# A change to a kernel

A Trainium2 kernel in Tile. Each change is traced through the code before it is run; then its result is given, and at the end why.

## The inputs

From the reference program:

~~~python
D_MODEL = 1024
BATCH = 1
SEQ = 256
DEPTH = 2
HEAD_DIM = 64
A_HEADS = 6
A_WIDTH = A_HEADS * HEAD_DIM
B_Q_HEADS = 6
B_KV_HEADS = 2
B_WIDTH = B_Q_HEADS * HEAD_DIM
B_KV_WIDTH = B_KV_HEADS * HEAD_DIM
C_HEADS = 4
C_WIDTH = C_HEADS * HEAD_DIM
D_MIX = A_WIDTH + B_WIDTH + C_WIDTH
IN_SPLITS = (3 * A_WIDTH, A_WIDTH, 2 * A_HEADS, 2 * A_HEADS,
             B_WIDTH, B_KV_WIDTH, B_KV_WIDTH,
             2 * C_WIDTH, C_WIDTH, C_WIDTH, C_WIDTH)
D_IN = sum(IN_SPLITS)
CONV_K = 5
GDN_CHUNK = 64
HGRN_CHUNK = 64
Q_BLOCK = 128
GRID_W = 64
ROPE_AXIS_DIM = HEAD_DIM // 2
ROPE_THETA = 10000.0
MEM_TOKENS = 256
X_HEADS = 4
X_HEAD_DIM = D_MODEL // X_HEADS
D_FF = 2816
N_EXPERTS = 8
TOP_K = 2
D_FF_EXPERT = 3584
MOE_BLOCK = 128
N_DENSE = (DEPTH + 1) // 2
N_MOE = DEPTH // 2
DN_ALPHA = (2 * DEPTH) ** 0.25
DN_BETA = (8 * DEPTH) ** -0.25
LN_EPS = 1e-5
RMS_EPS = 1e-6
kernel_name = 'hybrid_parallel_heads_deepnorm_encoder'
~~~

The reference program's inputs, by name, type and shape:

~~~text
x: float32 [1, 256, 1024]
mem: float32 [1, 256, 1024]
w_in: float32 [2, 1024, 3480]
conv_w: float32 [2, 5, 1152]
gdn_a_log: float32 [2, 2, 6]
gdn_dt_bias: float32 [2, 2, 6]
gdn_norm_w: float32 [2, 64]
q_norm_w: float32 [2, 64]
k_norm_w: float32 [2, 64]
hgrn_lb_logits: float32 [2, 256]
hgrn_norm_w: float32 [2, 64]
w_out: float32 [2, 1024, 1024]
ln1_g: float32 [2, 1024]
ln1_b: float32 [2, 1024]
xq: float32 [2, 1024, 1024]
xk: float32 [2, 1024, 1024]
xv: float32 [2, 1024, 1024]
xo: float32 [2, 1024, 1024]
ln2_g: float32 [2, 1024]
ln2_b: float32 [2, 1024]
ffn_wg: float32 [1, 1024, 2816]
ffn_wu: float32 [1, 1024, 2816]
ffn_wd: float32 [1, 2816, 1024]
moe_router: float32 [1, 1024, 8]
moe_wg: float32 [1, 8, 1024, 3584]
moe_wu: float32 [1, 8, 1024, 3584]
moe_wd: float32 [1, 8, 3584, 1024]
ln3_g: float32 [2, 1024]
ln3_b: float32 [2, 1024]
~~~

## The kernel

This version passes the check below. Parts that the changes do not touch are left out, as marked.

~~~python
import math
from collections import defaultdict
from contextlib import ExitStack, contextmanager
import numpy as np
import concourse.bass as bass
import concourse.tile as tile
from concourse import mybir
from concourse._compat import with_exitstack
F32 = mybir.dt.float32
F32R = mybir.dt.float32r
I32 = mybir.dt.int32
U32 = mybir.dt.uint32
AF = mybir.ActivationFunctionType
OP = mybir.AluOpType
AX = mybir.AxisListType
PSUM = bass.MemoryType.PSUM
P = 128
D = 1024
KT = D // P
S = 256
NH = S // P
L = 2
HD = 64
AH, AW = 6, 384
CH, CW = 4, 256
D_IN = 3480
D_FF = 2816
NE = 8
# ... lines 29 to 41 left out
NX = 1
HSB = 1
# ... lines 44 to 57 left out
HALF = P // 2
LEVELS = (16, 8, 4, 2, 1)
def _constants():
# ... lines 61 to 64 left out
    parts = {}
# ... lines 66 to 72 left out
    parts["iotas"] = np.tile(p[None, :], (P, 1))
    e = np.arange(NE)
    parts["lower"] = np.tile((e[None, :] < e[:, None])[None], (P, 1, 1))
# ... lines 76 to 107 left out
        parts[k] = parts.pop(k)
    cols, where = [], {}
    at = 0
# ... lines 111 to 116 left out
def _tiles():
# ... lines 118 to 121 left out
    def down(i, n):
        return [(i, k, 2, 0, D) for k in range(0, n // P, 2)]
# ... lines 124 to 142 left out
    for name, tiles in _tiles().items():
        at = 0
# ... lines 145 to 149 left out
def tile_encoder(ctx: ExitStack, tc: tile.TileContext, a: dict, out: bass.AP, cw: dict):
    nc = tc.nc
    V, A, G, T, SY = nc.vector, nc.scalar, nc.gpsimd, nc.tensor, nc.sync
# ... lines 153 to 155 left out
    psa = ctx.enter_context(tc.tile_pool(name="psa", bufs=3, space=PSUM))
    psf = ctx.enter_context(tc.tile_pool(name="psf", bufs=1, space=PSUM))
    psb = ctx.enter_context(tc.tile_pool(name="psb", bufs=4, space=PSUM))
# ... lines 159 to 161 left out
    turn = [0]
    pbank = lambda name: bank(psb, "pb", name)
    qbank = lambda name: bank(psa, "pa", name)
    fbank = lambda name: bank(psf, "pf", name)
    def abank(name):
        turn[0] = (turn[0] + 1) % 4
        return bank(psa, "pa", name) if turn[0] else bank(psf, "pf", name)
    ln_end, gate, pieces = [], [-GATED], [PM]
    raws, parts, halves, last_load = [], [], [], []
# ... lines 171 to 175 left out
    def weights(name, bufs=2, side="left", ring=parts):
        with tc.tile_pool(name="W" + name, bufs=bufs, side=side, reuse_waits="tile") as pool:
# ... lines 178 to 182 left out
    cmx = cst.enter_context(tc.tile_pool(name="cmx", bufs=1, reuse_waits="tile"))
# ... lines 184 to 189 left out
    ident = small("ident")
# ... lines 191 to 194 left out
    before = small("before")
# ... lines 196 to 213 left out
    rows = cmx.tile([P, L, 280], F32, name="rows")
# ... lines 215 to 254 left out
    def in_turn(i):
        e = i.ins.engine
        if e in pinned:
            tc.add_manual_dep(i.ins, pinned[e].ins.name, mybir.DependencyInfo(
                mybir.DependencyClass.NoSync, mybir.DependencyReason.DATA), reason="in_turn")
        pinned[e] = i
    def wload(name, i, k0, n0, c0, n1, late=(), whole=None):
        n = n0 * n1
        W = rotate(parts)
        raw = rotate(raws).tile([P, 2048], F32, name="wr")
        at = where[name, i, k0, n0, c0, n1]
# ... lines 266 to 272 left out
        with ExitStack() as es:
# ... lines 274 to 277 left out
            if whole and whole[0] is not None:
                es.enter_context(tc.If(whole[0]))
            for s in (slice(j, j + c) for j in range(0, n, c)):
                act_i = A.activation(h[:, s], raw[:, s], AF.Copy)
                if whole:
                    in_turn(act_i)
                s0, s1 = s.start, s.stop
                if s0 < g:
                    m = slice(s0, min(s1, g))
                    dve_i = V.tensor_sub(l[:, m], raw[:, m], R_(h[:, m]))
                    if whole:
                        in_turn(dve_i)
# ... lines 290 to 293 left out
        return (v(h), v(l), v(raw)) if whole is not None else (v(h), v(l))
    def wload_halves(name, i, k0, n0, c0, n1, cols):
        n = n0 * n1
        raw = rotate(raws).tile([P, 2048], F32, name="wr")
        at = where[name, i, k0, n0, c0, n1]
        SY.dma_start(raw[:, :n], a[name][at:at + P * n].rearrange("(p n) -> p n", p=P))
        raw = raw[:, :n].rearrange("p (a b) -> p a b", a=n0)
        for j in range(2):
            W = halves[0]
            src = raw[:, :, j * n1 // 2:(j + 1) * n1 // 2] if cols else raw[:, j * n0 // 2:(j + 1) * n0 // 2]
            m = n0 if cols else n0 // 2
            h, l = (W.tile([P, 1024], F32R, name=t)[:, :n // 2].rearrange("p (a b) -> p a b", a=m) for t in ("hh", "hl"))
            A.activation(h, src, AF.Copy)
# ... lines 307 to 309 left out
    def run(steps):
        for _ in steps:
            pass
    def together(*parts):
        done = [0.0] * len(parts)
        live = list(range(len(parts)))
        while live:
            i = min(live, key=lambda i: done[i])
            try:
                done[i] = next(parts[i])
            except StopIteration:
                live.remove(i)
    def later(gen, n):
        while True:
            with tc.high_priority(offset=-n):
                i = next(gen, None)
            if i is None:
# ... lines 327 to 332 left out
    def proj_feat_steps(name, i, c0, ncol, xh, xl, evac, bank_=None):
        for c in range(0, ncol, 256):
# ... lines 335 to 339 left out
            for f in range(w // P):
                if small:
                    wh, wl = next(small)
                ps = (bank_ or pbank)("ps_f")
# ... lines 344 to 350 left out
    def proj_tok_steps(name, i, c0, w, xh, xl, evac, banks=None):
        pss = [b("ps_t") for b in banks or (pbank, pbank)]
# ... lines 353 to 366 left out
    def evac_split(h, l, ps):
        return A.activation(h, ps, AF.Copy), V.tensor_sub(l, ps, R_(h))
    def rms_rstd(dst, ss, n, bias=None):
        A.activation(dst, ss, AF.Ln, bias=eps_b, scale=1.0 / n)
        A.activation(dst, dst, AF.Exp, scale=-0.5, bias=z_b if bias is None else bias)
    def slots(pool, tag, size, bufs):
        def g(name, dims, dt=F32):
# ... lines 374 to 379 left out
            return t.rearrange(f"p ({' '.join(names)}) -> p {' '.join(names)}",
                               **{k: v for k, v in zip(names[1:], dims[1:])})
        return g
    def log_sig(dst, src):
        A.activation(dst, src, AF.Exp, scale=-1.0)
        A.activation(dst, dst, AF.Ln, bias=1.0)
    def sigm(dst, src):
        log_sig(dst, src)
        A.activation(dst, dst, AF.Exp, scale=-1.0)
    def mixer(l, xh, xl, kctx):
        wi = ("w_in", l)
        with tc.tile_pool(name=f"mx{l}", bufs=1, reuse_waits="tile") as M, ExitStack() as mctx:
# ... lines 392 to 399 left out
            def ev_conv(f, ps):
# ... lines 401 to 405 left out
                A.activation(cpad[:, 2:S + 2], ps, AF.Copy)
                cv = cwt[:, l, f]
                V.tensor_scalar(qs(f), cpad[:, 0:S], cv[:, 0:1], None, op0=OP.mult)
                for t in range(1, 5):
                    V.scalar_tensor_tensor(qs(f), cpad[:, t:t + S], cv[:, t:t + 1], qs(f),
                                           op0=OP.mult, op1=OP.add)
# ... lines 412 to 428 left out
            def products(w, f0):
                pk = [bank(psa, "pa", w)[:, :AW].rearrange("p (t f i) -> p t f i", t=NH, f=3) for _ in range(2)]
                for hf in range(NH):
                    for h in range(AH):
                        e, f = h % 2, h // 2
                        r = slice(e * 64, e * 64 + 64)
                        for c in range(2):
                            o = slice(c * 64, c * 64 + 64)
                            ts = slice(hf * P + c * 64, hf * P + c * 64 + 64)
                            T.matmul(pk[e][o, hf, f, :], qkv[1][r, f, ts], qkv[f0 // 3][r, f, ts], start=True, stop=True)
                return pk
            def A1():
# ... lines 441 to 444 left out
                V.tensor_add(dt[:, 0], bd[:, :, 12:24], rows[:, l, None, 12:24].to_broadcast([P, NH, 12]))
                V.scalar_tensor_tensor(dt[:, 1], dt[:, 0], -1.0, dt[:, 0], op0=OP.mult, op1=OP.max)
                A.activation(dt[:, 1], dt[:, 1], AF.Exp, scale=-1.0)
                A.activation(dt[:, 2], dt[:, 1], AF.Ln, bias=1.0)
                V.scalar_tensor_tensor(dt[:, 0], dt[:, 0], 0.0, dt[:, 2], op0=OP.max, op1=OP.add)
# ... lines 450 to 466 left out
                pk = products("ps_kk", 3)
# ... lines 468 to 472 left out
                for n, ch in enumerate(chains):
# ... lines 474 to 483 left out
                    for q in range(4):
# ... lines 485 to 488 left out
                        else:
                            A.activation(o, i, AF.Copy)
                V.transpose(f2(rt), f2(rb))
                V.tensor_scalar(wm, rt, -1.0, None, op0=OP.mult)
# ... lines 493 to 500 left out
            def A1c(LT, wm):
# ... lines 502 to 509 left out
                for n, ch in enumerate(chains):
                    one, two = (U, Tt) if ch[1] == 0 else (Tt, U)
                    A.activation(one[ch], wb[:, :, n * 6:n * 6 + 6].rearrange("p j h -> p h j"), AF.Copy)
                    V.transpose(fl(two[ch]), fl(one[ch]))
                Ys = small_t("rb")
                for ch in chains:
# ... lines 516 to 518 left out
                    for q in range(4):
                        r = slice(q * 32, q * 32 + 32)
                        A.activation(u64[r, :, (q % 2) * 32:(q % 2) * 32 + 32], U[ch][r], AF.Copy)
# ... lines 522 to 524 left out
                    for c in range(2):
# ... lines 526 to 529 left out
                        A.activation(Y[t], ps1[t], AF.Copy)
                        for h in range(AH):
                            T.matmul(ps2[s, h, :], Y[t, h, :], U[ch][t, h, :], start=True, stop=True)
                        V.tensor_scalar(u64[s, :, cs], ps2[s], -1.0, None, op0=OP.mult)
                    U64[ch] = u64
                return U64
            def A1b(beta, ld, DB):
                unit(0, 2)
                unit(2, 1)
                pq = products("ps_kq", 0)
# ... lines 540 to 543 left out
                for w in range(2):
                    for hf in range(NH):
                        ps = bank(psa, "pa", "ps_kv")
                        for f in range(3):
                            T.transpose(ps[:, f * P:(f + 1) * P], qkv[1 + w][:, f, hf * P:(hf + 1) * P], ident)
                        A.activation(kv[w][hf], ps[:, :AW].rearrange("p (h d) -> p h d", h=AH), AF.Copy)
# ... lines 550 to 572 left out
            def A2(k_t, v_t, beta, ef, cdp, fb, AT, U64, col_b):
# ... lines 574 to 578 left out
                for hf in range(NH):
                    for d in range(2):
# ... lines 581 to 589 left out
                        A.activation(uv, ps, AF.Copy)
# ... lines 591 to 597 left out
                        for c in range(2):
# ... lines 599 to 606 left out
                            A.activation(wt[:, :, c, :], ps, AF.Copy)
# ... lines 608 to 638 left out
                for hf in range(NH):
# ... lines 640 to 673 left out
                    for f in range(3):
                        T.transpose(ps[:, f * P:(f + 1) * P], oa[:, 2 * f:2 * f + 2].rearrange("p h d -> p (h d)"), ident)
                    o = (slice(None), slice(0, 3), slice(hf * P, hf * P + P))
                    evac_split(mh[o], ml[o], ps[:, :AW].rearrange("p (f t) -> p f t", f=3))
            zs = [g_("zs", (AH, HD)) for _ in range(NH)]
            bd = M.tile([P, NH, 24], F32, name="bd")
            def ev_z(hf, ps):
# ... lines 681 to 683 left out
                G.tensor_mul(zs[hf], zs[hf], rows[:, l, None, 24:88].to_broadcast([P, AH, HD]))
# ... lines 685 to 698 left out
            A.activation(bdT[0:24], pb[0:24, :S], AF.Copy)
            pb = bank(psb, "pb", "ps_bt")[:, :NH * 24].rearrange("p (h c) -> p h c", h=NH)
            for hf in range(NH):
                T.transpose(pb[:, hf], bdT[0:24, hf * P:hf * P + P], ident[0:24, 0:24])
            A.activation(bd, pb, AF.Copy)
# ... lines 704 to 711 left out
            def ev_q(f, ps):
                sgm = g2("sgm", (S,))
                sigm(sgm, ps)
                V.scalar_tensor_tensor(qc[:, f], sgm, 0.125, ps, op0=OP.mult, op1=OP.mult)
# ... lines 716 to 718 left out
            def ev_c0(hf, ps):
                A.activation(vb[:, hf].rearrange("p h d -> p (h d)"), ps[:, 0:128], AF.Copy)
                log_sig(sg[hf][:, 0], ps[:, 128:384])
            def ev_c1(hf, ps):
                log_sig(sg[hf][:, 1], ps[:, 0:256])
                A.activation(ci[:, hf], ps[:, 256:512], AF.Copy)
# ... lines 725 to 731 left out
            halves.append(hst.enter_context(tc.tile_pool(name=f"wh{l}", bufs=2, side="right", reuse_waits="tile")))
# ... lines 733 to 735 left out
            def fill():
                yield from proj_tok_steps(*wi, 3 * AW, AW, xh, xl, ev_z, (qbank, fbank))
                yield from proj_tok_steps(
                    *wi, 1560, 512, xh, xl,
                    lambda hf, ps: A.activation(qk[hf], ps.rearrange("p (h d) -> p h d", h=8), AF.Copy), (qbank, fbank))
# ... lines 741 to 753 left out
            ME = (wst if l == L - 1 else kctx).enter_context(
                tc.tile_pool(name=f"me{l}", bufs=1, side="right", reuse_waits="tile"))
# ... lines 756 to 759 left out
            def more():
# ... lines 761 to 764 left out
            together(A2(*a2), mixer_b(l, M, g2, qk, vb, mh, ml), more())
            rest = lambda: run(memory_v(l, 1, *mem, vx, (qbank, qbank)))
        return mh, ml, kx, vx, rest, ME
    def memory(parts):
        mr = rotate(raws).tile([P, 2048], F32, name="wr").rearrange("p (k t) -> p k t", k=KT)
        SY.dma_start(mr, a["memT"].rearrange("(k p) t -> p k t", p=P))
        for k0 in (0, 4):
            evac_split(*(t[:, k0:k0 + 4] for t in (*parts, mr)))
        return parts
    def memory_k(l, memh, meml, kx):
        n = 0
        for _ in proj_feat_steps("xk", l, 0, D, memh, meml, lambda f, ps: A.activation(kx[:, f], ps, AF.Copy), fbank):
            n += 1
            yield n / 64
    def memory_v(l, c, memh, meml, vx, banks=None):
        n = 0
        for _ in proj_tok_steps("xv", l, c * 512, 512, memh, meml,
                                lambda hf, ps: A.activation(vx[:, hf, c * 512:c * 512 + 512], ps, AF.Copy), banks):
            n += 1
            yield n / 16
    def head_norm(M, o, nh, gate, tag):
# ... lines 786 to 788 left out
        V.tensor_reduce(ss[:, 0], sq, axis=AX.X, op=OP.add)
# ... lines 790 to 792 left out
    def softmax_rows(M, ps, n, scale, pt):
        st = M.tile([P, 3, n], F32, name="sm", bufs=3)
        V.tensor_reduce(st[:, 0], ps, axis=AX.X, op=OP.max)
        V.tensor_scalar(st[:, 0], st[:, 0], -scale, None, op0=OP.mult)
        for i in range(n):
            A.activation(pt[:, i], ps[:, i], AF.Exp, scale=scale, bias=st[:, 0, i:i + 1], accum_out=st[:, 1, i:i + 1])
        V.reciprocal(st[:, 2], st[:, 1])
        for i in range(n):
            V.tensor_scalar(pt[:, i], pt[:, i], st[:, 2, i:i + 1], None, op0=OP.mult)
    def mixer_b(l, M, g_, qk, vb, mh, ml):
        qkT = [M.tile([P, 2, S], F32, name="qkT", bufs=2) for _ in range(2)]
        for hf in range(NH):
# ... lines 805 to 808 left out
            V.tensor_reduce(ss[:, 0], rt, axis=AX.X, op=OP.add)
            rms_rstd(ss[:, 1], ss[:, 0], HD)
            V.tensor_mul(q, q, ss[:, 1, :, None].to_broadcast([P, 8, HD]))
            G.tensor_mul(q[:, 0:6], q[:, 0:6], rows[:, l, None, 88:152].to_broadcast([P, 6, HD]))
            G.tensor_mul(q[:, 6:8], q[:, 6:8], rows[:, l, None, 152:216].to_broadcast([P, 2, HD]))
# ... lines 814 to 826 left out
            for f in range(4):
                T.transpose(ps[:, f], rt[:, 2 * f:2 * f + 2].rearrange("p h d -> p (h d)"), ident)
            for i in range(2):
                A.activation(qkT[i][:, :, hf * P:hf * P + P], ps[:, 2 * i:2 * i + 2], AF.Copy)
        for t in range(3):
            for e in range(2):
# ... lines 833 to 839 left out
                pt = g_("pt", (2, S))
                softmax_rows(M, ps, 2, 0.125, pt)
                pp = bank(psb, "pb", "ps_PT").rearrange("p (k q) -> p k q", k=2)
                for hf in range(NH):
                    for k in range(2):
                        T.transpose(pp[:, k, hf * P:hf * P + P], pt[:, hf, k * P:k * P + P], ident)
                A.activation(PT, pp, AF.Copy)
# ... lines 847 to 851 left out
                evac_split(mh[oe, 3 + h // 2, :], ml[oe, 3 + h // 2, :], po[oe, :S])
                yield (e + 2 * t + 1) / 6
    def mixer_c(l, MS, big, c2, g2, M, sg, qc, ci, cg, oc):
# ... lines 855 to 857 left out
        for hf in range(NH):
            sl = g_("sl", (2, CW))
            A.activation(sl, sg[hf], AF.Exp, scale=-1.0)
            if l > 0:
                V.tensor_mul(sl, sl, lb[:, 1, None, :].to_broadcast([P, 2, CW]))
                V.tensor_add(sl, sl, lb[:, 0, None, :].to_broadcast([P, 2, CW]))
                A.activation(sg[hf], sl, AF.Ln)
            sign = 1.0 if l > 0 else -1.0
            kf.append(g_("kf", (2, CW)))
            V.tensor_scalar(kf[hf], sl, -1.0, 1.0, op0=OP.mult, op1=OP.add)
            lfh.append(M.tile([P, 2, CW], F32R, name="lfh", bufs=2))
            lfl.append(M.tile([P, 2, CW], F32R, name="lfl", bufs=2))
            A.activation(lfh[hf], sg[hf], AF.Copy, scale=sign)
            V.scalar_tensor_tensor(lfl[hf], sg[hf], sign, R_(lfh[hf]), op0=OP.mult, op1=OP.subtract)
        kT = [c2("kT", (2, S)) for _ in range(2)]
        for hf in range(NH):
            ps = bank(psb, "pb", "ps_kT").rearrange("p (d h t) -> p d h t", d=2, h=2)
            for d in range(2):
                for hp in range(2):
                    T.transpose(ps[:, d, hp], kf[hf][:, d, hp * P:hp * P + P], ident)
            for d in range(2):
                A.activation(kT[d][:, :, hf * P:hf * P + P], ps[:, d], AF.Copy)
# ... lines 880 to 883 left out
        for hf in range(NH):
# ... lines 885 to 891 left out
            qd.append(g_("qd", (2, 2, P)))
# ... lines 893 to 908 left out
        for step in range(7):
            for d in range(2):
# ... lines 911 to 922 left out
                else:
                    for hp in range(2):
                        V.scalar_tensor_tensor(sa[m // 4][:, m % 4, hp], sa[n // 4][:, n % 4, hp], cd[d][:, hp, n:n + 1], ps[:, hp],
                                               op0=OP.mult, op1=OP.add)
        pa = M.tile([P, NH, CH, 32], F32, name="pa")
        yield 0.5
        for hf in range(NH):
            tok = slice(hf * P, hf * P + P)
            pss = [bank(psb, "pb", "ps_P")[:, :AW].rearrange("p (l h i) -> p l h i", l=6, h=2) for _ in range(2)]
            for l0, l1 in ((0, 3), (3, 5)):
                X = []
                for d in range(2):
                    X.append(big("X", (3, 2, P)))
# ... lines 936 to 958 left out
            for e in range(2):
# ... lines 960 to 966 left out
                V.tensor_reduce(pa[:, hf, e::2], mk.rearrange("p l h i -> p h i l"), axis=AX.X, op=OP.add)
        for hf in range(NH):
# ... lines 969 to 974 left out
            A.activation(o, po, AF.Copy)
# ... lines 976 to 987 left out
            G.tensor_mul(gt, gt, rows[:, l, None, 216:280].to_broadcast([P, CH, HD]))
            head_norm(MS, o, CH, gt, "c")
    def mixed_c(oc, mh, ml):
        for hf in range(NH):
            ps = bank(psb, "pb", "ps_mC")
            for f in range(2):
                T.transpose(ps[:, f * P:(f + 1) * P], oc[hf][:, 2 * f:2 * f + 2].rearrange("p h d -> p (h d)"), ident)
            o = (slice(None), slice(6, 8), slice(hf * P, hf * P + P))
            evac_split(mh[o], ml[o], ps[:, :CW].rearrange("p (f t) -> p f t", f=2))
# ... lines 997 to 1000 left out
    def affine(e, x, mean, rstd, lp, to=None):
        if e is V:
            to = x if to is None else to
            V.scalar_tensor_tensor(to, x, mean, lp[:, 0], op0=OP.subtract, op1=OP.mult)
            V.scalar_tensor_tensor(to, to, rstd, lp[:, 1], op0=OP.mult, op1=OP.add)
        else:
            G.tensor_scalar(x, x, mean, rstd, op0=OP.subtract, op1=OP.mult)
            G.tensor_mul(x, x, lp[:, 0])
            G.tensor_add(x, x, lp[:, 1])
    def resid_ln(l, i, pool, srcs, rows_ready=None, parts=None):
# ... lines 1011 to 1013 left out
        def add(hf, c, ps):
            xs = x[:, hf, c * 512:c * 512 + 512]
            V.scalar_tensor_tensor(xs, xs, ALPHA, ps, op0=OP.mult, op1=OP.add)
        th, tl = parts() if parts else opT("xT")
        def norm(hf):
# ... lines 1019 to 1023 left out
            for c in range(2):
# ... lines 1025 to 1027 left out
                for k in range(4):
                    T.transpose(ps[:, k, :], x[:, hf, (4 * c + k) * P:(4 * c + k + 1) * P], ident)
                o = (slice(None), slice(4 * c, 4 * c + 4), slice(hf * P, (hf + 1) * P))
                ln_end[:] = evac_split(th[o], tl[o], ps)
        srcs(add, norm)
        gate[0] = FREE0 if i == 0 else FREE
        if rows_ready is not None:
# ... lines 1035 to 1038 left out
    def tok_out(w, xh, xl):
        def srcs(add, norm):
            ws = [[wload(*w, kh * 4, 4, c * 512, 512) for kh in range(2)] for c in range(2)]
            pss = [[bank(psb, "pb", "ps_t") for _ in range(2)] for _ in range(NH)]
            for hf, ks in ((0, range(0, 6)), (1, range(0, HOLD)), (0, range(6, KT)), (1, range(HOLD, KT))):
                ts = slice(hf * P, (hf + 1) * P)
                for c in range(2):
                    ps = pss[hf][c]
                    for k in ks:
                        wh, wl = ws[c][k // 4]
# ... lines 1049 to 1053 left out
                    if ks[-1] == KT - 1:
                        add(hf, c, ps)
# ... lines 1056 to 1058 left out
    def cross(l, mh, ml, kx, vx, rest, ME):
        with (tc.tile_pool(name=f"cx{l}", bufs=1, reuse_waits="tile") as C,
              tc.tile_pool(name=f"lp{l}", bufs=1, reuse_waits="tile") as LP):
            qx = C.tile([P, KT, S], F32, name="qx", tag="qx")
            xh, xl = resid_ln(l, 0, LP, tok_out(("w_out", l), mh, ml), parts=lambda: pair(ME, "xT"))
            rest()
            oh, ol = opT("ox")
            def probs(h):
# ... lines 1067 to 1071 left out
                pt = C.tile([P, NH, S], F32, name="pt", tag="pt", bufs=2)
                softmax_rows(C, ps, NH, 1.0 / 16, pt)
                return pt
            def values(h, pt):
                pp = abank("ps_xp").rearrange("p (k q) -> p k q", k=2)
                for hf in range(NH):
                    for k in range(2):
                        T.transpose(pp[:, k, hf * P:hf * P + P], pt[:, hf, k * P:k * P + P], ident)
                PT = C.tile([P, 2, S], F32, name="PT", bufs=2)
                A.activation(PT, pp, AF.Copy)
# ... lines 1082 to 1086 left out
                evac_split(oh[:, 2 * h:2 * h + 2], ol[:, 2 * h:2 * h + 2], po)
            pt = None
            for h in range(XH):
                proj_feat("xq", l, h * 256, 256, xh, xl,
                          lambda f, ps: A.activation(qx[:, 2 * h + f], ps, AF.Copy))
                if h:
                    values(h - 1, pt)
                pt = probs(h)
            values(XH - 1, pt)
# ... lines 1096 to 1098 left out
            def ready(hf):
                A.activation(tok[0][:, hf], x[:, hf], AF.Copy)
                G.tensor_sub(tok[1][:, hf], x[:, hf], R_(tok[0][:, hf]))
            return resid_ln(l, 1, LP, tok_out(("xo", l), oh, ol), rows_ready=ready), tok
    def ffn(l, i, xh, xl):
        with tc.tile_pool(name=f"ff{l}", bufs=1, reuse_waits="tile") as FP:
            nch = D_FF // 256
            def srcs(add, norm):
                ys = [[bank(psb, "pb", "ps_y") for _ in range(2)] for _ in range(NH)]
                def down(c, hh, hl):
                    dh, dl = wload("ffn_wd", i, 2 * c, 2, 0, D)
                    for hf in range(NH):
                        ts = slice(hf * P, hf * P + P)
                        for k in range(2):
                            b, e = c == 0 and k == 0, c == nch - 1 and k == 1
                            for n in range(2):
                                ns = slice(n * 512, n * 512 + 512)
                                T.matmul(ys[hf][n], hh[:, k, ts], dh[:, k, ns], start=b, stop=False)
                                T.matmul(ys[hf][n], hh[:, k, ts], dl[:, k, ns], start=False, stop=False)
                                T.matmul(ys[hf][n], hl[:, k, ts], dh[:, k, ns], start=False, stop=e)
                        if c == nch - 1:
                            for n in range(2):
                                add(hf, n, ys[hf][n])
                    if c == nch - 1:
                        for hf in range(NH):
                            norm(hf)
                prev = None
                for c in range(nch):
                    hh = FP.tile([P, 2, S], F32R, name="hh", bufs=3)
                    hl = FP.tile([P, 2, S], F32R, name="hl", bufs=3)
                    gs = FP.tile([P, 2, S], F32, name="gs", bufs=2)
                    gu = [wload(w, i, 0, KT, c * 256, 256) for w in ("ffn_wg", "ffn_wu")]
                    for f in range(2):
# ... lines 1132 to 1139 left out
                        sigm(gs[:, f], ps[:, 0])
                        V.tensor_mul(gs[:, f], gs[:, f], ps[:, 0])
                        V.tensor_mul(gs[:, f], gs[:, f], ps[:, 1])
                    A.activation(hh, gs, AF.Copy)
                    V.tensor_sub(hl, gs, R_(hh))
                    if prev:
                        down(*prev)
                    prev = (c, hh, hl)
                down(*prev)
            return resid_ln(l, 2, FP, srcs)
    def moe(l, i, xh, xl, xth, xtl):
        with weights("r3", NX, ring=raws), tc.tile_pool(name="mo", bufs=1, reuse_waits="tile") as O:
            pl = bank(psb, "pb", "ps_rt")[:, :4 * NE].rearrange("p (h w e) -> p h w e", h=NH, w=2)
            ps = bank(psb, "pb", "ps_r")
            for hf in range(NH):
                ts = slice(hf * P, hf * P + P)
                for k in range(KT):
                    T.matmul(pl[:, hf], xh[:, k, ts], rts[:, k], start=k == 0, stop=False, skip_group_check=True)
                    T.matmul(pl[:, hf, 0], xl[:, k, ts], rts[:, k, 0], start=False, stop=k == KT - 1, skip_group_check=True)
            sm = lambda nm: O.tile([P, NH, NE], F32, name=nm)
            bc = lambda ap: ap[:, :, None].to_broadcast([P, NH, NE])
            lg, rank, oh1, oh2, gate, sel = (sm(n) for n in ("lg", "rank", "oh1", "oh2", "gate", "sel"))
            m = O.tile([P, 6, NH], F32, name="m12")
            V.tensor_reduce(lg, pl.rearrange("p h w e -> p h e w"), axis=AX.X, op=OP.add)
            own = lg[:, :, :, None].to_broadcast([P, NH, NE, NE])
            other = lg[:, :, None, :].to_broadcast([P, NH, NE, NE])
            ge = O.tile([P, 2, 2 * P], F32, name="ge", tag="hs", bufs=HSB)
# ... lines 1167 to 1171 left out
            V.tensor_reduce(rank, eq, axis=AX.X, op=OP.add)
            V.tensor_scalar(sel, rank, 1.5, None, op0=OP.is_lt)
            for j, oh in ((0, oh1), (1, oh2)):
                V.tensor_scalar(oh, rank, float(j), None, op0=OP.is_equal)
                V.tensor_mul(gate, lg, oh)
                V.tensor_reduce(m[:, j], gate, axis=AX.X, op=OP.add)
            V.tensor_sub(m[:, 2], m[:, 1], m[:, 0])
            A.activation(m[:, 3], m[:, 2], AF.Exp)
            V.tensor_scalar(m[:, 4], m[:, 3], 1.0, None, op0=OP.add)
            V.reciprocal(m[:, 4], m[:, 4])
            V.tensor_mul(m[:, 5], m[:, 3], m[:, 4])
            V.tensor_mul(oh1, oh1, bc(m[:, 4]))
            V.tensor_mul(oh2, oh2, bc(m[:, 5]))
            V.tensor_add(gate, oh1, oh2)
            pp = ps[:, 16:16 + 4 * NE].rearrange("p (w h e) -> p w h e", w=2, h=NH)
            T.matmul(pp[:, 0], before, sel, start=True, stop=True)
            T.matmul(pp[:, 1], ones, sel, start=True, stop=True)
            slot = sm("slot")
            V.tensor_scalar(slot, sel, -1000.0, 1000.0, op0=OP.mult, op1=OP.add)
            V.tensor_add(slot, slot, pp[:, 0])
            V.tensor_add(slot[:, 1], slot[:, 1], pp[:, 1, 0])
            cnt = O.tile([P, NE + 1], F32, name="cnt")
            cnti = O.tile([P, NE + 1], I32, name="cnti")
            few = O.tile([P, 2, NE], F32, name="few")
            upper = O.tile([P, P], F32, name="upper")
            def counting():
                V.tensor_copy(cnt[:, 0:NE], pp[:, 1, 0])
                V.tensor_add(cnt[:, 0:NE], cnt[:, 0:NE], pp[:, 1, 1])
                V.tensor_reduce(cnt[:, NE:NE + 1], cnt[:, 0:NE], axis=AX.X, op=OP.max)
                in_turn(V.tensor_copy(cnti, cnt))
# ... lines 1202 to 1208 stand in the diff
                packs = sl is slot
                keep = lambda *ins: [in_turn(i) for i in ins if packs]
                pd = O.tile([P, NH, P], F32R, name="pd", tag="pd", bufs=2)
                for hf in range(NH):
                    i = V.tensor_scalar(pd[:, hf], iotas, sl[:, hf, e:e + 1], None, op0=OP.is_equal)
                    keep(i)
                if not pd_end:
                    counting()
                pd_end.append(i)
                many = None
                if packs:
                    load = lambda *on: nc.values_load(cnti[0:1, e:e + 1], engines=[i.engine for i in on], min_val=0, max_val=S)
                    c = load(T)
                    many = c > HALF, load(A, V) > HALF, c <= HALF
                g = act.tile([P, 2, KT, P], F32R, name="xg", tag="opTl" if lane else "opTh")
                gw = O.tile([P, KT, P], F32, name=f"gw{lane}") if packs else None
                at = [None, None]
                def rows_of(n):
                    ns = slice(n * 512, n * 512 + 512)
                    pg = qbank("ps_gr")
# ... lines 1229 to 1235 stand in the diff
                    pg = spare("ps_gt").rearrange("p (k t) -> p k t", k=4)
                    for k in range(4):
                        keep(T.transpose(pg[:, k], at[n][:, k * P:(k + 1) * P], ident))
                    at[n] = pg
                def take(n):
                    ks = slice(4 * n, 4 * n + 4)
                    keep(*evac_split(g[:, 0, ks], g[:, 1, ks], at[n]))
                def take_whole(n):
                    if packs:
                        keep(A.activation(gw[:, 4 * n:4 * n + 4], at[n], AF.Copy))
                return (g[:, 0], g[:, 1], gw), many, (rows_of, turn_rows, take, take_whole)
            def expert_run(lanes, sl, late=False, summed=None):
# ... lines 1248 to 1254 stand in the diff
                            if j == 0:
                                turn(many, i)
                            T.matmul(out, h[:, k], wl, start=False, stop=False)
                            T.matmul(out, l[:, k], wh, start=False, stop=z)
                    def paired():
                        for j in range(0, len(ws), 2):
                            for f in range(2):
# ... lines 1262 to 1269 stand in the diff
                    with tc.If(many[0]) as c:
# ... lines 1271 to 1300 stand in the diff
                            dh, dl, w = ws[f // 2]
# ... lines 1302 to 1308 stand in the diff
                    cols = iotas
                    if many is not None:
                        cols = O.tile([P, P], F32, name="cols")
                        keep(V.scalar_tensor_tensor(cols, upper, few[:, 0, e:e + 1], iotas, op0=OP.mult, op1=OP.add))
                    for hf in range(NH):
                        keep(V.tensor_scalar(pg[:, hf], cols, sl[:, hf, e:e + 1], None, op0=OP.is_equal))
                    yield
                    pT = fbank("ps_pT")
                    for hf in range(NH):
                        keep(T.matmul(pT[:, S:S + 1], pg[:, hf], gate[:, hf, e:e + 1], start=hf == 0, stop=hf == NH - 1))
                    for hf in range(NH):
                        keep(T.transpose(pT[:, hf * P:hf * P + P], pg[:, hf], ident))
                    yield
                    gs = O.tile([P, 1], F32, name="gs", bufs=2)
                    pgT = O.tile([P, S], F32R, name="pgT", tag="pd", bufs=2)
                    keep(A.activation(gs, pT[:, S:S + 1], AF.Copy))
                    keep(A.activation(pgT, pT[:, :S], AF.Copy))
                    yield
                    final = e == steps[-1][0]
                    def take(n):
                        yh = O.tile([P, 512], F32R, name="yh", tag="hh", bufs=2)
                        yl = O.tile([P, 512], F32R, name="yl", tag="hl", bufs=2)
                        keep(A.activation(yh, ye[n], AF.Copy, scale=gs))
                        keep(V.scalar_tensor_tensor(yl, ye[n], gs, R_(yh), op0=OP.mult, op1=OP.subtract))
                        return yh, yl
                    def give(n, yh, yl):
                        pos = [bank(psb, "pb", "ps_co") for _ in range(NH)]
                        for part, last in ((yh, False), (yl, True)):
                            for hf in range(NH):
                                keep(T.matmul(pos[hf], pgT[:, hf * P:hf * P + P], part, start=not last, stop=last))
                        for hf in range(NH):
                            xs = x[:, hf, n * 512:n * 512 + 512]
                            if first:
                                keep(V.scalar_tensor_tensor(xs, xs, ALPHA, pos[hf], op0=OP.mult, op1=OP.add))
                            else:
                                keep(V.tensor_add(xs, xs, pos[hf]))
                            if final and summed:
                                summed(hf, n)
                    if final:
                        for n in range(2):
                            y = take(n)
                            yield
                            give(n, *y)
                        yield
                        return
                    ys = [take(n) for n in range(2)]
                    yield
                    for n in range(2):
                        give(n, *ys[n])
# ... lines 1358 to 1365 stand in the diff
                    for p, q in zip(lanes[1], lanes[0][LEAD:]):
                        steps += [p, q]
                    steps += lanes[1][len(lanes[0]) - LEAD:]
                order, made = [], {}
                for n, step in enumerate(steps):
                    order += [(*step, "g", 0), (*step, "g", 1), (*step, "u", 0), (*step, "u", 1)]
                    if n:
                        order += [(*steps[n - 1], "d", 0), (*steps[n - 1], "d", 1)]
                order += [(*steps[-1], "d", 0), (*steps[-1], "d", 1)]
                def split(n=1):
                    for _ in range(n):
                        if not order:
                            return
                        e, c, w, j = key = order.pop(0)
                        cond = () if counts[e] is None else counts[e][1:2]
                        held = ()
                        if late and (e, c) == steps[0]:
                            cond, held = (None,), ln_end[:1]
                        if w == "d":
# ... lines 1385 to 1393 stand in the diff
                        ye[:] = [pbank("ps_ye") for _ in range(2)]
# ... lines 1395 to 1401 stand in the diff
                when = lambda n, point, f, *args: todo[n, point].append(lambda: f(*args))
                def at(n, point):
                    for f in todo.pop((n, point), ()):
                        f()
                def begin(e, lane, spare):
                    gs, many, job = gather(e, sl, lane, spare)
                    counts[e] = many
                    states[e] = gs, many, job, []
                def end(e):
                    _, many, _, ye = states[e]
                    states[e] = combine(e, many, ye, late and e == steps[0][0])
                    go(states[e])
                job = lambda e, i, n: states[e][2][i](n)
                more = lambda e: go(states[e])
                begin(steps[0][0], 0 if late else 1, pbank)
                for lane, of in enumerate(lanes):
                    for e in dict(of):
                        n = steps.index((e, 0))
                        if n:
                            when(n - 1, "G", begin, e, lane, fbank)
                            when(n - 1, "T", job, e, 0, 0)
                            when(n - 1, "U", job, e, 1, 0)
                            when(n - 1, "U", job, e, 0, 1)
                            when(n - 1, "F", job, e, 2, 0)
                            when(n - 1, "F", job, e, 3, 0)
                            when(n - 1, "D", job, e, 1, 1)
                            when(n - 1, "S", job, e, 2, 1)
                            when(n - 1, "S", job, e, 3, 1)
                for e in {e: 0 for e, c in steps}:
                    n = steps.index((e, NC - 1))
                    when(n, "T", end, e)
                    when(n, "U", more, e)
                    when(n, "S", more, e)
                    if n + 1 < len(steps):
                        when(n + 1, "M", more, e)
                        when(n + 2, "G", more, e)
                        when(n + 2, "U", more, e)
                split(2)
                e = steps[0][0]
                for f, n in zip((0, 0, 1, 2, 1, 2, 3, 3), (0, 1, 0, 0, 1, 1, 0, 1)):
                    job(e, f, n)
                split(2)
# ... lines 1444 to 1481 stand in the diff
            shift = O.tile([P, 1], F32, name="shift")
            def stats(hf, n):
                return V.bn_stats(st[:, hf, n], x[:, hf, n * 512:n * 512 + 512])
            def finish():
                normed = rotate(raws).tile([P, 2048], F32, name="wr").rearrange("p (h d) -> p h d", h=NH)
                for hf in range(NH):
                    V.bn_aggr(mv[:, hf, 0:2], st[:, hf])
                A.activation(mv[:, :, 2], mv[:, :, 1], AF.Sqrt, bias=lne_b)
                V.reciprocal(mv[:, :, 3], mv[:, :, 2])
                V.scalar_tensor_tensor(shift, mv[:, 0, 0:1], -1.0, mv[:, 0, 3:4], op0=OP.mult, op1=OP.mult)
                for hf in range(NH):
                    for n in range(2):
                        ns = slice(n * 512, n * 512 + 512)
                        xs, to = x[:, hf, ns], normed[:, hf, ns]
                        if hf == 0 and n == 1:
                            A.activation(to, xs, AF.Identity, bias=shift, scale=mv[:, hf, 3:4])
                            G.tensor_mul(to, to, lp[:, 0, ns])
                            G.tensor_add(to, to, lp[:, 1, ns])
                        else:
                            affine(V, xs, mv[:, hf, 0:1], mv[:, hf, 3:4], lp[:, :, ns], to)
                        SY.dma_start(out[hf * P:(hf + 1) * P, n * 512:n * 512 + 512], to)
            expert_run((range(NE // 2), range(NE // 2, NE)), slot, late=True, summed=lambda hf, n: in_turn(stats(hf, n)))
# ... lines 1504 to 1508 left out
            with tc.If(big > P):
                for e in range(NE):
                    ce = nc.values_load(cnti[0:1, e:e + 1], min_val=0, max_val=S)
                    with tc.If(ce > P):
                        expert_run([[e]], slot2)
# ... lines 1514 to 1518 left out
    with tc.tile_pool(name="xin", bufs=1) as xin:
        xt = xin.tile([P, KT, S], F32, name="xt")
        for k0 in (0, 4):
            ks = slice(k0, k0 + 4)
            SY.dma_start(xt[:, ks], a["xT"].rearrange("(k p) t -> p k t", p=P)[:, ks])
            evac_split(xh[:, ks], xl[:, ks], xt[:, ks])
    KX = ctx.enter_context(tc.tile_pool(name="kx", bufs=1, side="right", reuse_waits="tile"))
    raws.append(KX)
    wst = ctx.enter_context(ExitStack())
    wst.enter_context(weights("a", side="right"))
    for l in range(L):
# ... lines 1530 to 1535 left out
        last = l == L - 1
        if last:
            cst.close()
        more = ctx.enter_context(ExitStack())
        more.enter_context(weights(f"r{l}", NRAW - 2 if last else RB, ring=raws))
        more.enter_context(weights(f"c{l}", WL if last else WB))
        x2 = cross(l, mh, ml, kx, vx, rest, ME)
        kctx.close()
        raws.append(KX)
# ... lines 1545 to 1550 left out
        if not last:
            more.close()
def layout(inputs):
    f = {k: np.asarray(v) for k, v in inputs.items()}
    c, where = _constants()
    rows = np.concatenate([f["gdn_a_log"].reshape(L, 12), f["gdn_dt_bias"].reshape(L, 12), f["gdn_norm_w"],
                           f["q_norm_w"], f["k_norm_w"], f["hgrn_norm_w"]], 1)
    arrays = {
        "consts": c, "rows": rows, "lbl": f["hgrn_lb_logits"],
# ... lines 1560 to 1564 left out
    for k, tiles in _tiles().items():
# ... lines 1566 to 1582 left out
~~~

## The check

Each version is built for the chip and then run in the instruction-level simulator with its race detector on. The run must end, and the outputs must be finite and agree with the reference within bounds. A version can fail by a data race, a semaphore race, a deadlock, NaN or inf, wrong values, a read of memory that it has not written, or a refusal by the build. The simulator fills memory that was never written with NaN and refuses most reads of bytes that still belong to an earlier tile. Tile gives a tile its slot at its first write; tiles of one tag take their slots in the order in which the code first writes them, while other ready work may be reordered; a deadlock over slots is found when the kernel is built.

## Change 1, to the kernel above

~~~diff
--- before.py
+++ after.py
@@ -1202,7 +1202,7 @@
                 V.tensor_scalar(few[:, 0], cnt[:, 0:NE], HALF + 0.5, None, op0=OP.is_lt)
                 V.tensor_scalar(few[:, 1], few[:, 0], -1.0, 1.0, op0=OP.mult, op1=OP.add)
                 V.tensor_scalar(upper, iotas, HALF - 0.5, -float(HALF), op0=OP.is_gt, op1=OP.mult)
-            slot2 = sm("slot2")
+            slot2 = sel
             V.tensor_scalar(slot2, slot, -float(P), None, op0=OP.add)
             pd_end = []
             def gather(e, sl, lane, spare):
@@ -1229,7 +1229,7 @@
                     for i, src in enumerate((xth, xtl)):
                         for hf in range(NH):
                             keep(T.matmul(pg, pd[:, hf], src[:, hf, ns], start=i + hf == 0, stop=i + hf == NH))
-                    rows = O.tile([P, 512], F32, name="rows", tag="fe", bufs=2)
+                    rows = O.tile([P, 512], F32, name="rows", tag="hs", bufs=HSB)
                     keep(A.activation(rows, pg, AF.Copy))
                     at[n] = rows
                 def turn_rows(n):
@@ -1248,7 +1248,7 @@
                 NC = FE // 512
                 pend = []
                 turn = lambda many, *ins: [in_turn(i) for i in ins if many is not None]
-                def products(many, ws, h, l, hw, fold=None):
+                def products(many, ws, h, l, hw):
                     def passes():
                         for j, (out, k, wh, wl, _, b, z) in enumerate(ws):
                             i = T.matmul(out, h[:, k], wh, start=b, stop=False)
@@ -1262,8 +1262,6 @@
                                 out, k, _, _, w, _, _ = ws[j + f]
                                 T.matmul(out[f * HALF:f * HALF + HALF], hw[:, k, :HALF], w, start=ws[j][5], stop=ws[j + 1][6],
                                          skip_group_check=True)
-                        if fold:
-                            fold()
                     if many is None:
                         passes()
                         return
@@ -1271,30 +1269,31 @@
                         passes()
                     with c.Else():
                         paired()
-                def folds(e, pt):
+                def taken(pt):
                     fe = O.tile([P, 512], F32, name="fe", tag="fe", bufs=2)
-                    in_turn(A.activation(fe, pt, AF.Copy))
-                    return lambda: T.matmul(pt[:HALF], fold[e], fe, start=False, stop=True, skip_group_check=True)
-                def gates(gs, pt, ws, many, fo):
+                    in_turn(A.activation(fe, pt, AF.Copy)) if sl is slot else A.activation(fe, pt, AF.Copy)
+                    return fe
+                def gates(gs, pt, ws, many):
                     todo = []
                     for kh in range(2):
                         wh, wl, w = ws[kh]
                         for k4 in range(4):
                             k = kh * 4 + k4
                             todo.append((pt, k, wh[:, k4], wl[:, k4], w[:, k4], k == 0, k == KT - 1))
-                    products(many, todo, *gs, fo)
-                def turned(many, hs):
-                    pT = fbank("ps_hT").rearrange("p (f t) -> p f t", f=4)
-                    turn(many, *[T.transpose(pT[:, f], hs[:, f * P:f * P + P], ident) for f in range(4)])
-                    hw = None
-                    if many is not None:
-                        hw = O.tile([P, 4, P], F32, name="hw", bufs=1)
-                        turn(many, A.activation(hw, pT, AF.Copy))
+                    products(many, todo, *gs)
+                def turned(many, e, fes):
+                    pTs = [new("ps_hT").rearrange("p (f t) -> p f t", f=4) for new in (fbank, qbank)]
+                    for pT, fe in zip(pTs, fes):
+                        turn(many, *[T.matmul(pT[:, f], fe[:, f * P:f * P + P], fold[e], start=True, stop=True) for f in range(4)])
+                    hs = O.tile([P, 4, P], F32, name="hs", tag="hs", bufs=HSB)
+                    turn(many, A.activation(hs, pTs[0], AF.Silu))
+                    hw = O.tile([P, 4, P], F32, name="hw", bufs=1)
+                    turn(many, V.tensor_mul(hw, hs, pTs[1]))
                     hh = O.tile([P, 4, P], F32R, name="hh", tag="hh", bufs=2)
                     hl = O.tile([P, 4, P], F32R, name="hl", tag="hl", bufs=2)
-                    turn(many, *evac_split(hh, hl, pT))
+                    turn(many, *evac_split(hh, hl, hw))
                     return hh, hl, hw
-                def down(many, c, cols, rows, hs, ye, ws, fo):
+                def down(many, c, cols, rows, hs, ye, ws):
                     todo = []
                     for n in cols:
                         for f in rows:
@@ -1302,7 +1301,7 @@
                             b, z = c == 0 and f == 0, c == NC - 1 and f == 3
                             ns = slice(n * 512, n * 512 + 512)
                             todo.append((ye[n], f, dh[:, f % 2, ns], dl[:, f % 2, ns], w[:, f % 2, ns], b, z))
-                    products(many, todo, *hs, fo)
+                    products(many, todo, *hs)
                 def combine(e, many, ye, first):
                     keep = lambda *ins: turn(many, *ins)
                     pg = O.tile([P, NH, P], F32, name="pg", tag="pd", bufs=2)
@@ -1358,8 +1357,13 @@
                         yield
                 fold, counts = {}, {}
                 def folding(e):
-                    fold[e] = O.tile([P, HALF], F32, name="fold", bufs=2)
-                    V.tensor_scalar(fold[e], ident[:, HALF:], few[:, 0, e:e + 1], None, op0=OP.mult)
+                    if sl is not slot:
+                        fold[e] = ident
+                        return
+                    fold[e] = O.tile([P, P], F32, name="fold", bufs=2)
+                    lo, hi = slice(0, HALF), slice(HALF, P)
+                    V.scalar_tensor_tensor(fold[e][:, lo], ident[:, hi], few[:, 0, e:e + 1], ident[:, lo], op0=OP.mult, op1=OP.add)
+                    V.tensor_scalar(fold[e][:, hi], ident[:, hi], few[:, 1, e:e + 1], None, op0=OP.mult)
                 lanes = [[(e, c) for e in lane for c in range(NC)] for lane in lanes]
                 steps = lanes[0][:LEAD] if len(lanes) > 1 else lanes[0]
                 if len(lanes) > 1:
@@ -1385,9 +1389,9 @@
                             made[key] = wload("moe_wd", i * NE + e, 4 * c + 2 * j, 2, 0, D, (), cond)
                         else:
                             made[key] = wload("moe_w" + w, i * NE + e, j * 4, 4, c * 512, 512, held, cond)
-                def down_steps(many, e, c, hs, ye, by_cols=False):
+                def down_steps(many, e, c, fes, ye, by_cols=False):
                     split()
-                    parts = turned(many, hs)
+                    parts = turned(many, e, fes)
                     split()
                     yield
                     if c == 0:
@@ -1395,7 +1399,7 @@
                     ws = [made.pop((e, c, "d", j)) for j in range(2)]
                     for j in range(2):
                         cols, rows = ((j,), range(4)) if by_cols else (range(2), (2 * j, 2 * j + 1))
-                        down(many, c, cols, rows, parts, ye, ws, None)
+                        down(many, c, cols, rows, parts, ye, ws)
                         yield
                 go = lambda gen: next(gen) if gen else None
                 todo, states = defaultdict(list), {}
@@ -1444,38 +1448,35 @@
                 prev = None
                 for n, (e, c) in enumerate(steps):
                     gs, many, _, ye = states[e]
-                    if c == 0 and many is not None:
+                    if c == 0:
                         folding(e)
                     ptg, ptu = qbank("ps_gu"), qbank("ps_gu")
                     ws = [[made.pop((e, c, w, j)) for j in range(2)] for w in "gu"]
                     last = down_steps(*prev) if prev else None
-                    gates(gs, ptg, ws[0], many, None)
+                    gates(gs, ptg, ws[0], many)
                     at(n, "G")
                     go(last)
                     at(n, "T")
-                    fg = folds(e, ptg) if many is not None else None
-                    gates(gs, ptu, ws[1], many, fg)
+                    fes = [taken(ptg)]
+                    gates(gs, ptu, ws[1], many)
                     at(n, "U")
                     split()
-                    fu = folds(e, ptu) if many is not None else None
+                    fes.append(taken(ptu))
                     at(n, "F")
                     go(last)
-                    if fu:
-                        with tc.If(many[2]):
-                            in_turn(fu())
+                    prev = many, e, c, fes, ye
+                    if n == len(steps) - 1:
+                        final = down_steps(*prev, by_cols=True)
+                        go(final)
                     at(n, "D")
                     go(last)
-                    hs = O.tile([P, 512], F32, name="hs", tag="hs", bufs=HSB)
-                    turn(many, A.activation(hs, ptg, AF.Silu))
                     split()
                     at(n, "S")
                     split()
-                    turn(many, V.tensor_mul(hs, hs, ptu))
                     at(n, "M")
                     split()
-                    prev = many, e, c, hs, ye
-                last, comb = down_steps(*prev, by_cols=True), states[prev[1]]
-                for gen in last, last, comb, last, comb, comb:
+                last, comb = final, states[prev[1]]
+                for gen in last, comb, last, comb, comb:
                     go(gen)
             st = act.tile([P, NH, 2, 6], F32, name="bst", bufs=2)
             mv = act.tile([P, NH, 4], F32, name="mv", bufs=2)
~~~

### Trace

1. Inventory, in diff order.
 - `slot2 = sel` aliases the rank mask tile.
 - `rows` moves from tag "fe" (2 slots) to "hs" (HSB = 1).
 - `products`, `gates` and `down` lose `fold`/`fo`.
 - `folds` becomes `taken`, which copies PSUM to a "fe" tile.
 - `turned` takes two fe tiles, opens two banks (`fbank` in "pf", `qbank` in "pa"), multiplies by `fold[e]`, then does Silu into "hs", the product into `hw` (1 slot), and the split into "hh"/"hl".
 - `fold[e]` grows from [P,64] to [P,P], 2 buffers; it is `ident` when `sl` is not `slot`.
 - The main loop drops the per-step hs tile and the `many[2]` If. On the last step it runs `go(final)` between points "F" and "D". The tail loses one `last`.

2. Does `slot2 = sel` destroy a value still needed? `sel` feeds `T.matmul(pp[:, 0], before, sel...)`, `T.matmul(pp[:, 1], ones, sel...)` and the first `slot` line. All precede `V.tensor_scalar(slot2, slot, ...)`, and Tile tracks the write after the reads. Among printed lines nothing reads `sel` as a mask afterwards. Lines 1504 to 1508 are left out.

3. `rows` with one slot. The first gather runs jobs (0,0), (0,1), (1,0), so rows(1) is written before `turn_rows(0)` reads rows(0). Is that a cycle? PE chain: matmuls 0, matmuls 1, transposes 0. ACT chain: rows 0, rows 1, take 0. rows(1) on ACT waits for transposes 0 on PE, and those need only rows(0) and earlier PE work. The order can be met. At a middle handover, `turned` writes and consumes hs before "T". rows(0) is written at "T" and read at "U"; rows(1) is written at "U" and read at "D". The single slot serves them in sequence.

4. fe slots. Step n takes fe_g after "T" and fe_u after "U". `turned` at step n+1 reads both before that step's `taken(ptg)`. For n = 0, 1 and a middle step, two slots suffice. Each fe has all 128 rows and 512 columns written.

5. Fold values. For a count of at most 64, `few` = 1: the left half is ident[:, hi] + ident[:, lo], so rows p and p+64 are summed, and the right half is 0. For more, the left half is ident[:, lo] and the right half ident[:, hi], the full identity. `T.matmul(pT[:, f], fe[...], fold[e])` gives fe transposed with the halves summed. Operands are F32 in SBUF and the output is 4 × 128 columns, one bank. Each matmul's `start=True` clears bits, not the data of its neighbours, and none of them accumulates. `V.tensor_mul(hw, hs, pTs[1])` has one PSUM input, as VectorE allows. `few` is written by `counting()`, called in the first gather before the loop reaches `folding`.

6. "pa" with 3 slots at a handover step: ptg(n) a, ps_hT b, ps_gr c, ptu(n) b after the hw product, second ps_gr c after the rows copy. The ACT order is Silu, split, rows, taken. Each waits only on PE and VectorE work issued earlier, so no cycle here.

7. Last step, n = 55 (8 experts × 7 chunks, since 3584 / 512 = 7). Splits: d0(54) and d1(54) are made in the first `go(last)`, d0(55) after "U", and d1(55) inside `go(final)`. `made` therefore has every key before its pop.

8. `hw` has one slot. On this step `turned` for step 55 writes hw(55) before the third `go(last)`, whose `down` still reads hw(54). Does that lock up? The VectorE product waits for PE matmuls of down(54) j = 1. Those follow the final `turned` matmuls on PE and do not need hw(55). If PE can issue the final fold matmuls, hw alone closes no cycle. So the question moves to the banks those matmuls need.

9. The "pf" bank, `bufs=1`. Its users around step 55 include `turned` (`new in (fbank, qbank)`) and `combine` (`pT = fbank("ps_pT")`). For the last expert, `n = steps.index((e, NC - 1))` is 55, with `when(n, "T", end, e)`, `when(n, "U", more, e)` and `when(n, "S", more, e)`.
 - "T": `end` creates `combine`, and its first stage writes `pg` and yields.
 - "U": the second stage first-writes ps_pT in "pf" by matmuls and transposes, then yields.
 - "F", then `go(last)`, then `go(final)`: `turned` first-writes a new ps_hT in "pf".
 - "S": the third stage reads ps_pT by `keep(A.activation(gs, pT[:, S:S + 1], AF.Copy))` and `keep(A.activation(pgT, pT[:, :S], AF.Copy))`.
 The single slot stays with ps_pT until those two reads, which the code places after `go(final)`.

10. Can the scheduler lift the two reads above the final `turned`, as for rows in step 3? `keep` there is `turn(many, *ins)`, and in the main run every expert packs, so `many` is not None and each goes through `in_turn`. That adds an edge from the previous pinned instruction on the same engine. In the final `turned`, `turn(many, A.activation(hs, pTs[0], AF.Silu))` and the ACT half of `turn(many, *evac_split(hh, hl, hw))` are pinned as well, and earlier. Hence:
 - the gs copy must follow the final Silu on ACT;
 - the final Silu reads pTs[0], so it follows the final fold matmuls;
 - those matmuls are the first write of ps_hT in "pf" and need ps_pT released;
 - ps_pT is released only after the gs and pgT copies.
 The circle closes. No other "pf" slot exists.

11. Could ps_hT take the slot first? Tiles of one tag are first written in code order, and ps_pT's write at "U" comes earlier. Did the old order avoid this? There the last `turned` ran after the loop, past "S", so pT had been read. Ordinary experts avoid it too: at their ending step the only `turned` runs before "T". Only the moved `go(final)` lands between "U" and "S".

12. Remaining places. In the overflow run `many` is None, so nothing is pinned and the copies may go ahead; that run does not cure the main one. hh/hl at the end: hh(54) and hh(55) use two slots, and the tail's takes follow their releases. Tail stages: down j = 0, take 0, down j = 1, give 0 with take 1, give 1. The count fits. Space: fold adds 512 bytes a partition and slot2 gives back a little; the total cannot be formed.

13. Weighing. Values, operand rules and the shared "hs", "fe" and `hw` slots show no fault. The "pf" circle of step 10 depends on no timing: one bank, code order of first writes, and the pinned ACT order are all fixed. The forecast is a slot deadlock at the last step of the main expert run, found at build time.

Verdict before the run: it deadlocks (chance of passing: 4 in 100).

### Result

The version deadlocked.

~~~text
DeadlockException: Deadlock detected!
Tile ps_hT_20460 (needed by I-20462, InstMatmult from kernel.py::1287) is waiting for a slot of tag 'pf' of pool 'psf' (bufs=1); all of that tag's slots are held by ps_pT_20418.
If the tiles on a line above must be live at the same time, raise bufs= for their tag or give some of them another tag.
  line 1580, in kernel: with tile.TileContext(nc, schedule_with_timeline_sim=True) as tc:
~~~

## Trying a fix

Step 10 found it. In the message `ps_hT_20460` waits for tag 'pf' of 'psf' (bufs=1), held by `ps_pT_20418`. The last expert's `gs` and `pgT` copies must precede the added `go(final)`; point "F" provides that and keeps the early final turn.

~~~diff
--- before.py
+++ after.py
@@ -1436,5 +1436,5 @@
                     when(n, "T", end, e)
                     when(n, "U", more, e)
-                    when(n, "S", more, e)
+                    when(n, "F" if n + 1 == len(steps) else "S", more, e)
                     if n + 1 < len(steps):
                         when(n + 1, "M", more, e)
~~~

At the last step, "U" writes ps_pT and "F" copies it out; both pinned copies now precede the final Silu, so the bank frees before the new ps_hT. Other experts keep point "S". The copy `pgT` comes earlier in tag "pd", where `pg` holds the other of two slots, and the weights made early number three unconsumed. The remaining risk is a second fault over `hw`, space or a race that this deadlock hid. Chance of passing: 80 in 100.

The patched version passed the check.

The run confirms that reading the last expert's `ps_pT` at "F" cures the fault, with the one-slot `rows` of tag "hs" kept; the patched version was not run on a chip. "Other experts keep point "S"" fails in the overflow run: each `expert_run([[e]], slot2)` ends its own `steps`, so its copies move to "F" too. The early `go(final)` stays; those copies give up their later place. The output does not show whether the overflow run was entered, so for that run the move is known only to build.

## Why change 1 failed

The deciding rule is that a one-slot tag passes on only when the earlier tile's last read can come before the next tile's first write. The slot count is in the message and in `bufs=1`; the order of the reads comes from the edges of `in_turn`. Before the change the last `turned` ran after the loop, past "S". The patched line issues the same reads earlier, so the bank is released without a new slot.

On a chip. The build stops while the instructions are being ordered, so no program exists and nothing reaches a chip.

The trace in hindsight. No fault of the patched version shows against the trace. Steps 9 to 11 decided it, and they hold. The recounts hold: 8 × 7 = 56 steps, so the last is 55; two folds grow from 512 to 1024 bytes a partition in all, adding 512; the three `comb` calls in the tail match the remaining stages. The patched version settles, as far as the check reaches, the doubts of steps 2, 3, 6 and 8, since it keeps `slot2 = sel`, `rows` with one "hs" slot, the three "pa" slots and the single `hw`. Step 12 formed no space total; that the patched version was built shows that the tiles fit.

To carry over. When a generator stage that takes a tile from a one-slot tag is moved earlier, list every other tile of that tag whose write is issued before the new place and whose reads are issued after it. If those reads must follow, by a pin or by a dependency across engines, an instruction of the moved stage that needs the new tile, the slot can never be released.
